# A change to a kernel

A Trainium2 kernel in Tile for eight cores. Each change is traced through the code before it is run; then its result is given, and at the end why.

## The reference

~~~python
import jax, jax.numpy as jnp
from jax import lax
import numpy as np
D_MODEL = 1024
BATCH = 1
SEQ = 2048
DEPTH = 1
HEAD_DIM = 64
N_HEADS = D_MODEL // HEAD_DIM
N_HEADS_A = N_HEADS // 2
N_KV_A = N_HEADS_A // 4
N_HEADS_B = N_HEADS - N_HEADS_A
N_KV_B = N_HEADS_B // 4
D_FF = 4 * D_MODEL
GRID_W = 64
BLOCK = 128
WINDOW = 128
N_BUCKETS = 32
MAX_DISTANCE = 128
ROPE_THETA = 10000.0
EPS = 1e-6
NEG_INF = -1e30
IN_WIDTHS = (N_HEADS_A * HEAD_DIM, N_KV_A * HEAD_DIM, N_KV_A * HEAD_DIM,
             N_HEADS_B * HEAD_DIM, N_KV_B * HEAD_DIM, N_KV_B * HEAD_DIM)
IN_TOTAL = sum(IN_WIDTHS)
kernel_name = "hybrid_axial_global_window_sink_encoder"
def rmsnorm(x, g):
    xf = x.astype(jnp.float32)
    y = xf * lax.rsqrt(jnp.mean(xf * xf, axis=-1, keepdims=True) + EPS)
    return (y * g.astype(jnp.float32)).astype(x.dtype)
def _rope_half(x, ang):
    cos = jnp.cos(ang).astype(x.dtype)
    sin = jnp.sin(ang).astype(x.dtype)
    x1, x2 = jnp.split(x, 2, axis=-1)
    return jnp.concatenate([x1 * cos - x2 * sin, x2 * cos + x1 * sin], axis=-1)
def axial_rope(x, row, col):
    half = HEAD_DIM // 2
    nf = half // 2
    freqs = ROPE_THETA ** (-jnp.arange(nf, dtype=jnp.float32) / nf)
    ang_r = row.astype(jnp.float32)[:, None] * freqs[None, :]
    ang_c = col.astype(jnp.float32)[:, None] * freqs[None, :]
    return jnp.concatenate([_rope_half(x[..., :half], ang_r),
                            _rope_half(x[..., half:], ang_c)], axis=-1)
def t5_bucket(rel):
    nb = N_BUCKETS // 2
    ret = (rel > 0).astype(jnp.int32) * nb
    n = jnp.abs(rel)
    max_exact = nb // 2
    nf = jnp.maximum(n, 1).astype(jnp.float32)
    large = max_exact + (jnp.log(nf / max_exact) / np.float32(np.log(MAX_DISTANCE / max_exact))
                         * (nb - max_exact)).astype(jnp.int32)
    large = jnp.minimum(large, nb - 1)
    return ret + jnp.where(n < max_exact, n, large)
def global_axial_gqa(q, k, v, gq, gk):
    bsz, s_len = q.shape[0], q.shape[1]
    rows = s_len // GRID_W
    row = jnp.repeat(jnp.arange(rows, dtype=jnp.int32), GRID_W)
    col = jnp.tile(jnp.arange(GRID_W, dtype=jnp.int32), rows)
    q = rmsnorm(q, gq).transpose(0, 2, 1, 3)
    k = rmsnorm(k, gk).transpose(0, 2, 1, 3)
    v = v.transpose(0, 2, 1, 3)
    q = axial_rope(q, row, col)
    k = axial_rope(k, row, col)
    grp = N_HEADS_A // N_KV_A
    nblk = s_len // BLOCK
    qb = jnp.moveaxis(q.reshape(bsz, N_KV_A, grp, nblk, BLOCK, HEAD_DIM), 3, 0)
    scale = HEAD_DIM ** -0.5
    def one_block(qblk):
        s = jnp.einsum('bkgqd,bksd->bkgqs', qblk, k).astype(jnp.float32) * scale
        p = jax.nn.softmax(s, axis=-1).astype(v.dtype)
        return jnp.einsum('bkgqs,bksd->bkgqd', p, v)
    o = lax.map(one_block, qb)
    return o.transpose(1, 0, 4, 2, 3, 5).reshape(bsz, s_len, N_HEADS_A * HEAD_DIM)
def window_sink_gqa(q, k, v, sink, rel_table):
    bsz, s_len = q.shape[0], q.shape[1]
    grp = N_HEADS_B // N_KV_B
    nblk = s_len // BLOCK
    span = 3 * BLOCK
    qb = jnp.moveaxis(q.transpose(0, 2, 1, 3).reshape(bsz, N_KV_B, grp, nblk, BLOCK, HEAD_DIM), 3, 0)
    pad = ((0, 0), (0, 0), (BLOCK, BLOCK), (0, 0))
    kp = jnp.pad(k.transpose(0, 2, 1, 3), pad)
    vp = jnp.pad(v.transpose(0, 2, 1, 3), pad)
    a = jnp.arange(BLOCK, dtype=jnp.int32)
    c = jnp.arange(span, dtype=jnp.int32)
    rel = c[None, :] - BLOCK - a[:, None]
    band = jnp.abs(rel) <= WINDOW
    bias = rel_table[t5_bucket(rel)]
    bias = bias.transpose(2, 0, 1).reshape(N_KV_B, grp, BLOCK, span).astype(jnp.float32)
    sink_l = sink.reshape(N_KV_B, grp, 1).astype(jnp.float32)
    scale = HEAD_DIM ** -0.5
    def one_block(args):
        qblk, n = args
        start = n * BLOCK
        kblk = lax.dynamic_slice_in_dim(kp, start, span, axis=2)
        vblk = lax.dynamic_slice_in_dim(vp, start, span, axis=2)
        kpos = start - BLOCK + c
        valid = band & ((kpos >= 0) & (kpos < s_len))[None, :]
        s = jnp.einsum('bkgqd,bksd->bkgqs', qblk, kblk).astype(jnp.float32) * scale + bias
        s = jnp.where(valid, s, NEG_INF)
        m = jnp.maximum(jnp.max(s, axis=-1), sink_l)
        p = jnp.exp(s - m[..., None])
        denom = jnp.sum(p, axis=-1) + jnp.exp(sink_l - m)
        w = (p / denom[..., None]).astype(vblk.dtype)
        return jnp.einsum('bkgqs,bksd->bkgqd', w, vblk)
    o = lax.map(one_block, (qb, jnp.arange(nblk, dtype=jnp.int32)))
    return o.transpose(1, 0, 4, 2, 3, 5).reshape(bsz, s_len, N_HEADS_B * HEAD_DIM)
def setup_float32(seed: int = 0) -> dict:
    key = jax.random.key(0)
    ks = jax.random.split(key, 16)
    f32 = jnp.float32
    def gain(k, shape):
        return 1.0 + 0.02 * jax.random.normal(k, shape, f32)
    return {
        "x": jax.random.normal(ks[0], (BATCH, SEQ, D_MODEL), f32),
        "w_in": jax.random.normal(ks[1], (DEPTH, D_MODEL, IN_TOTAL), f32) * D_MODEL ** -0.5,
        "w_o": jax.random.normal(ks[2], (DEPTH, D_MODEL, D_MODEL), f32) * D_MODEL ** -0.5,
        "g_pre_mix": gain(ks[3], (DEPTH, D_MODEL)),
        "g_post_mix": gain(ks[4], (DEPTH, D_MODEL)),
        "q_norm_a": gain(ks[5], (DEPTH, HEAD_DIM)),
        "k_norm_a": gain(ks[6], (DEPTH, HEAD_DIM)),
        "sink_b": 0.5 * jax.random.normal(ks[7], (DEPTH, N_HEADS_B), f32),
        "rel_bias": 0.5 * jax.random.normal(ks[8], (N_BUCKETS, N_HEADS_B), f32),
        "g_pre_ffn": gain(ks[9], (DEPTH, D_MODEL)),
        "w_ffn_up": jax.random.normal(ks[10], (DEPTH, D_MODEL, D_FF), f32) * D_MODEL ** -0.5,
        "w_ffn_down": jax.random.normal(ks[11], (DEPTH, D_FF, D_MODEL), f32) * D_FF ** -0.5,
        "g_post_ffn": gain(ks[12], (DEPTH, D_MODEL)),
    }
def reference_float32(x, w_in, w_o, g_pre_mix, g_post_mix, q_norm_a, k_norm_a, sink_b, rel_bias,
              g_pre_ffn, w_ffn_up, w_ffn_down, g_post_ffn):
    bsz, s_len, _ = x.shape
    split_idx = [int(i) for i in np.cumsum(IN_WIDTHS)[:-1]]
    for l in range(DEPTH):
        h = rmsnorm(x, g_pre_mix[l])
        proj = h @ w_in[l]
        qa, ka, va, qb, kb, vb = jnp.split(proj, split_idx, axis=-1)
        qa = qa.reshape(bsz, s_len, N_HEADS_A, HEAD_DIM)
        ka = ka.reshape(bsz, s_len, N_KV_A, HEAD_DIM)
        va = va.reshape(bsz, s_len, N_KV_A, HEAD_DIM)
        qb = qb.reshape(bsz, s_len, N_HEADS_B, HEAD_DIM)
        kb = kb.reshape(bsz, s_len, N_KV_B, HEAD_DIM)
        vb = vb.reshape(bsz, s_len, N_KV_B, HEAD_DIM)
        out_a = global_axial_gqa(qa, ka, va, q_norm_a[l], k_norm_a[l])
        out_b = window_sink_gqa(qb, kb, vb, sink_b[l], rel_bias)
        mix = jnp.concatenate([out_a, out_b], axis=-1) @ w_o[l]
        x = x + rmsnorm(mix, g_post_mix[l])
        h = rmsnorm(x, g_pre_ffn[l])
        u = jax.nn.relu(h @ w_ffn_up[l])
        f = (u * u) @ w_ffn_down[l]
        x = x + rmsnorm(f, g_post_ffn[l])
    return x
_drawn_inputs = setup_float32
def setup_float32(seed=0):
    import zlib
    import numpy as np
    out = dict(_drawn_inputs(seed))
    spreads = {}
    factors = {'g_post_mix': 10.369,
     'q_norm_a': 8.0,
     'k_norm_a': 8.0,
     'sink_b': 64.0,
     'g_pre_ffn': 37.899,
     'g_post_ffn': 59.894}
    for name, (base, spread) in spreads.items():
        noise = np.random.default_rng([zlib.crc32(name.encode()), seed]).standard_normal(out[name].shape)
        drawn = base * np.exp(spread * noise) if base else spread * noise
        out[name] = __import__('jax').numpy.asarray(drawn.astype(out[name].dtype))
    for name, factor in factors.items():
        out[name] = (out[name] * factor).astype(out[name].dtype)
    return out
def setup_inputs():
    return {k: jnp.asarray(v).astype(jnp.bfloat16) for k, v in setup_float32(0).items()}
def reference(**inputs):
    out = reference_float32(**{k: v.astype(jnp.float32) for k, v in inputs.items()})
    return jax.tree.map(lambda v: v.astype(jnp.bfloat16), out)
~~~

## The kernel

This version passes the check below.

~~~python
import numpy as np
import ml_dtypes
import concourse.bass as bass
import concourse.tile as tile
from concourse import mybir
from concourse.libnrt import PhysicalAddress
from concourse.replica_groups import get_dma_mask_from_physical, logical_to_physical_core_id
F32 = mybir.dt.float32
BF = mybir.dt.bfloat16
FH = mybir.dt.float16
AF = mybir.ActivationFunctionType
OP = mybir.AluOpType
AX = mybir.AxisListType
GROUPS = [list(range(8))]
EPS = 1e-6
NEG = -1e30
KSC = 256.0
TWO_KSC = float(np.array([KSC, KSC], np.float16).view(np.float32)[0])
WD_FREE = 2
def input_shard_spec():
    return {"x": (None, ("core_a", "core_b", "hbm"), None)}
def _rope_tables():
    freqs = 10000.0 ** (-np.arange(16, dtype=np.float64) / 16)
    s = np.arange(2048)
    ar = (s // 64)[:, None] * freqs[None, :]
    ac = (s % 64)[:, None] * freqs[None, :]
    c = np.concatenate([np.cos(ar), np.cos(ar), np.cos(ac), np.cos(ac)], 1)
    sn = np.concatenate([-np.sin(ar), np.sin(ar), -np.sin(ac), np.sin(ac)], 1)
    return np.stack([c, sn], 1).astype(np.float32)
def _bucket_onehot():
    e = np.zeros((33, 512), np.float32)
    i = np.arange(512)
    rel = i - 255
    n = np.abs(rel)
    nf = np.maximum(n, 1).astype(np.float32)
    large = 8 + (np.log(nf / np.float32(8)) / np.float32(np.log(16.0)) * 8).astype(np.int32)
    large = np.minimum(large, 15)
    b = (rel > 0) * 16 + np.where(n < 8, n, large)
    inb = n <= 128
    e[b[inb], i[inb]] = 1.0
    e[32, ~inb] = NEG
    return np.ascontiguousarray(e[:, ::-1]).astype(ml_dtypes.bfloat16)
def _edge_masks():
    m = np.zeros((8, 128, 2), np.float32)
    m[0, :, 0] = NEG
    m[7, :, 1] = NEG
    return m
KB = 1024
def kernel(tc, ins, outs):
    nc = tc.nc
    V, A, G, T, SY = nc.vector, nc.scalar, nc.gpsimd, nc.tensor, nc.sync
    out = outs[0]
    rope_d = nc.inline_tensor(_rope_tables(), name="rope_tab")
    oneh_d = nc.inline_tensor(_bucket_onehot(), name="bucket_oh")
    edge_d = nc.inline_tensor(_edge_masks(), name="edge_mask")
    vt_d = nc.dram_tensor("vt_scratch", [8, 512], BF)
    pid = nc.gpsimd.partition_id()
    with tc.sbuf_pool(name="pers", bufs=1) as pp, \
            tc.psum_pool(name="ps_s", bufs=1) as pss, \
            tc.psum_pool(name="ps_t", bufs=3) as pst, \
            tc.psum_pool(name="ps_v", bufs=1) as psv, \
            tc.sbuf_pool(name="work", bufs=2) as wk, \
            tc.sbuf_pool(name="map", bufs=1) as xp:
        cursor = [0]
        def xt(shape, dt, name, bufs=1, at=None):
            size = int(np.prod(shape[1:])) * (4 if dt == F32 else 2)
            size = (size + 31) // 32 * 32
            if at is None:
                at = cursor[0]
                cursor[0] += size * bufs
            return xp.tile(shape, dt, name=name, offset=at, bufs=bufs)
        turn = [0]
        def stile(slot=None):
            if slot is None:
                slot = turn[0]
                turn[0] = 1 - slot
            return pss.tile([128, 2, 512], F32, name=f"s{slot}", tag=f"s{slot}")
        def ttile(shape, dt=F32, name="t"):
            return pst.tile(shape, dt, name=name, tag="st")
        A.preload_act_table_set("natural_log_exp_and_others")
        x = pp.tile([128, 2, 1024], BF, name="x")
        idh = pp.tile([128, 128], FH, name="idh")
        idb = pp.tile([128, 128], BF, name="idb")
        flip = pp.tile([128, 128], BF, name="flip")
        idm = pp.tile([128, 128], BF, name="idm")
        gpm = pp.tile([128, 1024], BF, name="gpm")
        gff = pp.tile([128, 1024], BF, name="gff")
        gpf = pp.tile([128, 1024], BF, name="gpf")
        snk = pp.tile([128, 8], BF, name="snk")
        snkp = pp.tile([128, 4, 2], F32, name="snkp")
        nsnkp = pp.tile([128, 4, 2], F32, name="nsnkp")
        two = pp.tile([128, 1], F32, name="two")
        eps = pp.tile([128, 1], F32, name="eps")
        x1 = [pp.tile([128, 1024], F32, name=f"x1_{t}") for t in range(2)]
        u2 = [pp.tile([128, 32, 128], BF, name=f"u2_{t}") for t in range(2)]
        h2T = [pp.tile([128, 8, 128], BF, name=f"h2T_{t}") for t in range(2)]
        evA = xt([128, 8, 772], FH, "evA")
        QA0 = [xt([128, 4, 128], FH, f"QA0_{t}") for t in range(2)]
        QA1 = [xt([128, 4, 128], FH, f"QA1_{t}") for t in range(2)]
        Qb = [xt([128, 4, 128], BF, f"Qb_{t}") for t in range(2)]
        Mx = [xt([128, 4, 128], BF, f"Mx_{t}") for t in range(2)]
        stgB = xt([128, 2, 2, 128], BF, "stgB")
        hal = [xt([128, 2, 128], BF, f"hal{i}") for i in range(2)]
        BT = xt([128, 8, 5, 128], BF, "BT")
        att = [xt([128, 1024], BF, f"att_{t}") for t in range(2)]
        wo = xt([128, 8, 1024], BF, "wo")
        pbase = cursor[0]
        cursor[0] += 5 * KB + 3 * KB + 3 * KB
        ATT_END = cursor[0]
        def ptile(name="p"):
            return xp.tile([128, 512], BF, name=name, offset=pbase, bufs=5, tag="p")
        def petile(name="pe"):
            return xp.tile([128, 2, 384], BF, name=name, offset=pbase + 5 * KB, bufs=2, tag="pe")
        def pTtile(name="pT"):
            return xp.tile([128, 2, 3, 128], BF, name=name, offset=pbase + 8 * KB, bufs=2, tag="pT")
        win = xt([128, 8, 1536], BF, "win")
        xT = [xt([128, 8, 128], FH, f"xT{t}") for t in range(2)]
        g8 = xt([8, 128], BF, "g8")
        g8T = xt([128, 8], F32, "g8T")
        dg = [xt([128, 128], FH, f"dg{t}") for t in range(2)]
        stgV = xt([128, 260], FH, "stgV")
        stgK = xt([128, 256], FH, "stgK")
        rope = xt([128, 2, 2, 64], F32, "rope")
        gq = xt([128, 64], BF, "gq")
        gk = xt([128, 64], BF, "gk")
        gqs = xt([128, 64], BF, "gqs")
        gks = xt([128, 64], BF, "gks")
        edge = xt([128, 2], F32, "edge")
        oneh = xt([33, 512], BF, "oneh")
        taug = xt([33, 8], BF, "taug")
        taup = xt([33, 8], BF, "taup")
        vts = xt([8, 512], BF, "vts")
        warm = xt([128, 512], BF, "warm")
        junk = xt([128, 2, 1024], BF, "junk")
        CQ = xt([128, 2, 64], F32, "CQ")
        SQ = xt([128, 2, 8, 64], F32, "SQ")
        CK = xt([128, 2, 64], F32, "CK")
        SK = xt([128, 2, 2, 64], F32, "SK")
        kr = xt([128, 2, 128], FH, "kr")
        kvb = xt([128, 2, 256], BF, "kvb")
        qbr = xt([128, 2, 4, 2, 64], BF, "qbr")
        qr = xt([128, 2, 4, 2, 64], FH, "qr")
        q1 = xt([128, 512], F32, "q1")
        sqf = xt([128, 2, 512], F32, "sqf")
        raf = xt([128, 2, 512], F32, "raf")
        rbf = xt([128, 2, 512], F32, "rbf")
        sqk = xt([128, 2, 128], F32, "sqk")
        rak = xt([128, 2, 128], F32, "rak")
        rbk = xt([128, 2, 128], F32, "rbk")
        ss = xt([128, 2], F32, "ss")
        rx = xt([128, 2], F32, "rx")
        EARLY_END = cursor[0]
        EN = mybir.EngineType
        order = tc.manual_schedule(engines={EN.PE, EN.Pool, EN.DVE, EN.Activation, EN.SP})
        order.__enter__()
        xin = ins["x"][0].rearrange("(t p) d -> p t d", p=128)
        wv = ins["w_in"][0].rearrange("(k p) f -> p k f", p=128)
        SY.dma_start(out=x[:, 0, :], in_=xin[:, 0, :])
        SY.dma_start(out=g8[:], in_=ins["g_pre_mix"][0].rearrange("(k p) -> k p", p=128))
        SY.dma_start(out=x[:, 1, :], in_=xin[:, 1, :])
        SY.dma_start(out=taug[0:32, :], in_=ins["rel_bias"][:, :])
        SY.dma_start(out=oneh[:], in_=oneh_d[:, :])
        for k in (0, 4):
            SY.dma_start(out=win[:, k:k + 4, 0:256], in_=wv[:, k:k + 4, 512:768])
        SY.dma_start(out=gk[:], in_=ins["k_norm_a"][0].partition_broadcast(128))
        SY.dma_start(out=gq[:], in_=ins["q_norm_a"][0].partition_broadcast(128))
        SY.dma_start(out=win[:, :, 512:1024], in_=wv[:, :, 0:512])
        SY.dma_start(out=win[:, :, 256:512], in_=wv[:, :, 1280:1536])
        def make_ident(dst, base, step, fill=1.0):
            G.memset(dst[:], 0.0)
            G.affine_select(out=dst[:], in_=dst[:], compare_op=OP.not_equal, fill=fill,
                            base=base, pattern=[[step, 128]], channel_multiplier=1)
        make_ident(idh, 0, -1)
        make_ident(idb, 0, -1)
        V.memset(warm[:], 0.0)
        V.memset(eps[:], EPS)
        V.memset(taug[32:33, :], 1.0)
        V.memset(two[:].bitcast(FH), KSC)
        A.copy(evA[64:128, :, 0:256].bitcast(F32), two[64:128].unsqueeze(2).to_broadcast([64, 8, 128]))
        V.memset(evA[0:64, :, 256:512].bitcast(F32), TWO_KSC)
        V.memset(stgV[:].bitcast(BF), 1.0)
        G.dma_start(out=rope[:], in_=rope_d[bass.ds(pid * 256, 256), :, :].rearrange("(t p) a d -> p t a d", p=128))
        G.dma_start(out=edge[:], in_=edge_d[bass.ds(pid, 1), :, :].rearrange("o p a -> (o p) a"))
        G.dma_start(out=snk[:], in_=ins["sink_b"][0].partition_broadcast(128))
        make_ident(flip, -127, 1)
        def clear(t):
            G.memset(QA0[t][64:128], 0.0)
            G.memset(QA1[t][0:64], 0.0)
            G.memset(Mx[t][:], 0.0)
        def warm_up(n):
            wps = ttile([128, 512], name="wps")
            for i in range(n):
                T.matmul(wps[:], lhsT=warm[:, 0:128], rhs=warm[:], start=True, stop=True)
        def rstd(dst, ssq, n):
            A.activation(dst, ssq, AF.Ln, bias=eps[:], scale=1.0 / n)
            A.activation(dst, dst, AF.Exp, scale=-0.5)
        exch = tc.collective(replica_groups=GROUPS, shared_outs=[hal[0][:], hal[1][:], evA[:]], sems=3)
        cc = exch.__enter__()
        G.tensor_copy(taup[:].rearrange("k (g s) -> k g s", s=2), taug[:].rearrange("k (s g) -> k g s", s=2))
        warm_up(8)
        A.activation(junk[:, 0], x[:, 0, :], AF.Square, accum_out=ss[:, 0:1])
        V.scalar_tensor_tensor(out=junk[:, 1], in0=x[:, 1, :], scalar=1.0, in1=x[:, 1, :], op0=OP.mult, op1=OP.mult,
                               accum_out=ss[:, 1:2])
        pg = ttile([128, 8], BF, name="pg")
        T.transpose(pg[:], g8[:], idb[0:8, 0:8])
        warm_up(3)
        for t in range(2):
            rstd(rx[:, t:t + 1], ss[:, t:t + 1], 1024)
            V.tensor_scalar(dg[t][:], idh[:], rx[:, t:t + 1], None, OP.mult)
        V.tensor_copy(g8T[:], pg[:])
        def bias_rows():
            pvt = ttile([8, 512])
            T.matmul(pvt[:], lhsT=taup[:], rhs=oneh[:], start=True, stop=True)
            A.copy(vts[:], pvt[:])
            SY.dma_start(out=vt_d[:, :], in_=vts[:])
            SY.dma_start(out=win[:, 0:4, 1024:1536], in_=wv[:, 0:4, 768:1280])
        def load_bias(E, h):
            return (E.dma_start(out=BT[:, h:h + 4, 1:3, :],
                                in_=bass.AP(vt_d, h * 512 + 1, [[1, 128], [512, 4], [1, 256]])),
                    E.dma_start(out=BT[:, h:h + 4, 4, :],
                                in_=bass.AP(vt_d, h * 512 + 257, [[1, 128], [512, 4], [1, 128]])))
        for t in range(2):
            for hf in range(2):
                pt = ttile([128, 4, 128])
                for k in range(4):
                    kk = hf * 4 + k
                    T.matmul(pt[:, k, :], lhsT=x[:, t, kk * 128:(kk + 1) * 128], rhs=dg[t][:], start=True, stop=True)
                V.tensor_tensor(xT[t][:, hf * 4:hf * 4 + 4, :], pt[:],
                                g8T[:, hf * 4:hf * 4 + 4].unsqueeze(2).to_broadcast([128, 4, 128]), OP.mult)
            if t == 0:
                bias_rows()
        def proj(ps, c0, w):
            for t, k in [(t, k) for t in range(2) for k in range(8)]:
                T.matmul(ps[:, t, 0:w], lhsT=xT[t][:, k, :], rhs=win[:, k, c0:c0 + w], start=k == 0, stop=k == 7)
        def proj1(ps, t, c0, ks):
            for k in ks:
                T.matmul(ps, lhsT=xT[t][:, k, :], rhs=win[:, k, c0:c0 + 512], start=k == 0, stop=k == 7)
        def swap_g(dst, g):
            for b in range(2):
                G.tensor_copy(dst[:].rearrange("p (a b c) -> p a b c", b=2, c=16)[:, :, b, :],
                              g[:].rearrange("p (a b c) -> p a b c", b=2, c=16)[:, :, 1 - b, :])
        swap_g(gks, gk)
        G.tensor_tensor(CK[:], rope[:, :, 0, :], gk[:].unsqueeze(1).to_broadcast([128, 2, 64]), OP.mult)
        for h in range(2):
            G.tensor_tensor(SK[:, :, h, :], rope[:, :, 1, :], gks[:].unsqueeze(1).to_broadcast([128, 2, 64]), OP.mult)
        swap_g(gqs, gq)
        G.tensor_scalar_mul(gq[:], gq[:], 0.125)
        G.tensor_scalar_mul(gqs[:], gqs[:], 0.125)
        G.tensor_tensor(CQ[:], rope[:, :, 0, :], gq[:].unsqueeze(1).to_broadcast([128, 2, 64]), OP.mult)
        def sin_q(t):
            G.tensor_tensor(SQ[:, t], rope[:, t, 1, :].unsqueeze(1).to_broadcast([128, 8, 64]),
                            gqs[:].unsqueeze(1).to_broadcast([128, 8, 64]), OP.mult)
        sin_q(0)
        pka = ttile([128, 2, 128])
        proj(pka, 0, 128)
        A.activation(sqk[:], pka[:], AF.Square)
        warm_up(2)
        psq0 = psv.tile([128, 512], F32, name="psq0", tag="pv")
        proj1(psq0[:], 0, 512, range(8))
        ms = wk.tile([128, 4], F32, name="msk")
        V.tensor_reduce(ms[:], sqk[:].rearrange("p t (h d) -> p (t h) d", d=64), AX.X, OP.add)
        rsk = wk.tile([128, 4], F32, name="rsk")
        rstd(rsk[:], ms[:], 64)
        V.tensor_tensor(rak[:].rearrange("p t (h d) -> p t h d", d=64), pka[:].rearrange("p t (h d) -> p t h d", d=64),
                        CK[:].unsqueeze(2).to_broadcast([128, 2, 2, 64]), OP.mult)
        for b in range(2):
            V.tensor_tensor(rbk[:].rearrange("p t (g b c) -> p t g b c", b=2, c=16)[:, :, :, b, :],
                            pka[:].rearrange("p t (g b c) -> p t g b c", b=2, c=16)[:, :, :, 1 - b, :],
                            SK[:].rearrange("p t h (a b c) -> p t (h a) b c", b=2, c=16)[:, :, :, b, :], OP.mult)
        V.tensor_tensor(rak[:], rak[:], rbk[:], OP.add)
        V.tensor_tensor(kr[:].rearrange("p t (h d) -> p (t h) d", d=64), rak[:].rearrange("p t (h d) -> p (t h) d", d=64),
                        rsk[:].unsqueeze(2).to_broadcast([128, 4, 64]), OP.mult)
        pk = ttile([128, 2, 128], FH)
        for t in range(2):
            T.transpose(pk[:, t, :], kr[:, t, :], idh[:])
        staged = A.copy(stgK[:], pk[:].rearrange("p t c -> p (t c)"))
        A.activation(sqf[:, 0], psq0[:], AF.Square)
        iA = 0
        for s in range(2):
            lo = s * 64
            iA += cc.remote_dma_broadcast_einops(evA[lo:lo + 64, :, s * 256:(s + 1) * 256], stgK[lo:lo + 64],
                                                 remote_sem=cc.sems[1], repeat="R p f -> S p R f")
        def after(inst, dep):
            tc.add_manual_dep(inst.ins, dep.ins.name,
                              mybir.DependencyInfo(mybir.DependencyClass.Sync, mybir.DependencyReason.DATA),
                              reason="bulk load behind the gather")
        after(SY.dma_start(out=win[:, 4:8, 1024:1536], in_=wv[:, 4:8, 768:1280]), staged)
        load_bias(SY, 0)
        ps = stile()
        proj(ps, 128, 384)
        def left_edge(h):
            V.tensor_scalar(BT[:, h:h + 4, 3, :], BT[:, h:h + 4, 4, :], edge[:, 0:1], None, OP.add)
        ms = [wk.tile([128, 8], F32, name="ms") for t in range(2)]
        rs = [wk.tile([128, 8], F32, name="rs") for t in range(2)]
        def rope_q(E, t, q, between=None):
            E.tensor_tensor(raf[:, t].rearrange("p (h d) -> p h d", d=64), q.rearrange("p (h d) -> p h d", d=64),
                            CQ[:, t].unsqueeze(1).to_broadcast([128, 8, 64]), OP.mult)
            for b in range(2):
                E.tensor_tensor(rbf[:, t].rearrange("p (g b c) -> p g b c", b=2, c=16)[:, :, b, :],
                                q.rearrange("p (g b c) -> p g b c", b=2, c=16)[:, :, 1 - b, :],
                                SQ[:, t].rearrange("p h (a b c) -> p (h a) b c", b=2, c=16)[:, :, b, :], OP.mult)
            if between:
                between()
            E.tensor_tensor(raf[:, t], raf[:, t], rbf[:, t], OP.add)
        def norm_q(E, t):
            E.tensor_tensor(qr[:, t].rearrange("p g s d -> p s g d"),
                            raf[:, t].rearrange("p (s g d) -> p s g d", s=2, d=64),
                            rs[t][:].rearrange("p (s g) -> p s g", s=2).unsqueeze(3).to_broadcast([128, 2, 4, 64]),
                            OP.mult)
        def qa_place(t, gs, copy):
            pq = ttile([128, len(gs), 128], FH)
            for g in gs:
                T.transpose(pq[:, g - gs[0], :], qr[:, t, g].rearrange("p s d -> p (s d)"), idh[:])
            copy(QA0[t][0:64, gs[0]:gs[-1] + 1, :], pq[0:64])
            copy(QA1[t][64:128, gs[0]:gs[-1] + 1, :], pq[64:128])
        def qb_place(t):
            pq = ttile([128, 4, 128], BF)
            for g in range(4):
                T.transpose(pq[:, g, :], qbr[:, t, g].rearrange("p s d -> p (s d)"), idb[:])
            A.copy(Qb[t][:], pq[:])
        def qb_scale(t, ps):
            A.activation(qbr[:, t].rearrange("p g s d -> p s g d"),
                         ps.rearrange("p (s g d) -> p s g d", s=2, d=64), AF.Copy, scale=0.125)
        def mean0():
            V.tensor_reduce(ms[0][:], sqf[:, 0].rearrange("p (h d) -> p h d", d=64), AX.X, OP.add)
            rstd(rs[0][:], ms[0][:], 64)
        rope_q(V, 0, psq0[:], mean0)
        norm_q(V, 0)
        A.copy(kvb[:], ps[:, :, 128:384])
        A.copy(stgV[:].bitcast(BF).rearrange("p (t s d) -> p t s d", s=2, d=65)[:, :, :, 0:64],
               ps[:, :, 0:128].rearrange("p t (s d) -> p t s d", d=64))
        psb0, psq1 = stile()[:, 0, :], stile()[:, 0, :]
        proj1(psb0, 0, 1024, range(4))
        pk = ttile([128, 2, 2, 128])
        for t in range(2):
            T.matmul(pk[:, 1 - t, 0, :], lhsT=kvb[:, t, 0:128], rhs=flip[:], start=True, stop=True)
        for t in range(2):
            T.matmul(pk[:, 1 - t, 1, :], lhsT=flip[:], rhs=kvb[:, t, 128:256], start=True, stop=True)
        edges = A.copy(stgB[:], pk[:])
        for d in load_bias(SY, 4):
            after(d, edges)
        G.tensor_copy(snkp[:], snk[:].rearrange("p (s g) -> p g s", s=2))
        G.tensor_scalar_mul(nsnkp[:], snkp[:], -1.0)
        make_ident(idm, 0, -1, -1.0 / KSC)
        clear(0)
        clear(1)
        for arm in tc.SwitchCoreId([mybir.EngineType.Pool]):
            rank = arm.logical % 8
            phys = [logical_to_physical_core_id(arm.logical - rank + r, arm.node_id_4) for r in range(8)]
            for side, peer in ((0, (rank + 1) % 8), (1, (rank + 7) % 8)):
                pa = PhysicalAddress.from_phys(phys[peer])
                cc.remote_dma(hal[side][:], stgB[:, side], remote_sem=cc.sems[0], pid=pa.pnc, routing_id=pa.rid,
                              dma_engine_mask=get_dma_mask_from_physical(phys[rank], phys[peer]))
        for arm in tc.SwitchCoreId([mybir.EngineType.Pool]):
            rank = arm.logical % 8
            phys = [logical_to_physical_core_id(arm.logical - rank + r, arm.node_id_4) for r in range(8)]
            total = sum(bin(get_dma_mask_from_physical(phys[p], phys[rank])).count("1")
                        for p in ((rank + 1) % 8, (rank + 7) % 8))
            cc.wait_inc(cc.sems[0], total, acquire=[hal[0][:], hal[1][:]], expected_ns=3000)
        iV = cc.remote_dma_broadcast_einops(evA[:, :, 512:772], stgV[:], remote_sem=cc.sems[2], repeat="R p f -> S p R f")
        cc.wait_inc(cc.sems[1], iA, acquire=[evA[:, :, 0:512]])
        arrived = cc.wait_inc(cc.sems[2], iV, acquire=[evA[:, :, 512:772]])
        exch.__exit__(None, None, None)
        sin_q(1)
        qa_place(0, (0, 1), V.tensor_copy)
        qa_place(0, (2, 3), A.copy)
        proj1(psq1, 1, 512, range(4))
        sq8 = sqf[:, 1].rearrange("p (h d) -> p h d", d=64)
        def second_q():
            A.copy(q1[:], psq1)
            rope_q(G, 1, q1[:])
            G.tensor_tensor(sqf[:, 1], q1[:], q1[:], OP.mult)
            w = 32
            while w:
                G.tensor_tensor(sq8[:, :, 0:w], sq8[:, :, 0:w], sq8[:, :, w:2 * w], OP.add)
                w //= 2
        def norm1():
            rstd(rs[1][:], sq8[:, :, 0], 64)
            norm_q(G, 1)
        late = []
        def late_qb(n):
            if not late:
                late.append(psv.tile([128, 512], F32, name="psb1", tag="pv"))
            for k in range(len(late) - 1, len(late) - 1 + n):
                proj1(late[0][:], 1, 1024, (k,))
                late.append(k)
            if len(late) == 9:
                qb_scale(1, late[0][:])
        def kv_b(blk):
            return hal[0] if blk == 0 else hal[1] if blk == 3 else stgB[:, 2 - blk]
        after(SY.dma_start(out=wo[:], in_=ins["w_o"][0].rearrange("(k p) f -> p k f", p=128)), arrived)
        after(SY.dma_start(out=gpm[:], in_=ins["g_post_mix"][0].partition_broadcast(128)), arrived)
        after(SY.dma_start(out=gff[:], in_=ins["g_pre_ffn"][0].partition_broadcast(128)), arrived)
        evA_bf = evA[:].bitcast(BF)
        def v_of(kt, s):
            c = 512 + (kt % 2) * 130 + s * 65
            return evA_bf[:, kt // 2, c:c + 65]
        bst = {}
        def b_front(t, g, slot=None):
            if g == 0:
                bst[t] = (wk.tile([128, 8, 64], F32, name="bo", bufs=1),
                          wk.tile([128, 4, 2], F32, name="nmb"), wk.tile([128, 4, 2], F32, name="dnb"))
            pv, nm, dn = bst[t]
            sb = stile(slot)
            own, far = (slice(0, 256), slice(256, 384)) if t == 0 else (slice(128, 384), slice(0, 128))
            if t == 0:
                for s in range(2):
                    T.matmul(sb[:, s, 0:384], lhsT=idb[:], rhs=BT[:, g * 2 + s, 1:4, :],
                             start=True, stop=False, skip_group_check=True)
            for s in range(2):
                lo = s * 64
                T.matmul(sb[:, s, own], lhsT=Qb[t][lo:lo + 64, g, :], rhs=stgB[lo:lo + 64, :, 0, :],
                         start=t == 1, stop=t == 1, skip_group_check=True)
            for s in range(2):
                lo = s * 64
                T.matmul(sb[:, s, far], lhsT=Qb[t][lo:lo + 64, g, :], rhs=hal[t][lo:lo + 64, 0, :],
                         start=t == 1, stop=True, skip_group_check=True)
            mx = wk.tile([128, 2], F32, name="mxb")
            if t == 0:
                V.tensor_reduce(mx[:], sb[:, :, 0:384], AX.X, OP.max)
                V.scalar_tensor_tensor(out=nm[:, g, :], in0=mx[:], scalar=-1.0, in1=nsnkp[:, g, :],
                                       op0=OP.mult, op1=OP.min)
            else:
                sf = [sb[:, s, 0:384].rearrange("p (b c) -> p b c", b=3) for s in range(2)]
                for s in range(2):
                    V.tensor_tensor_reduce(out=sf[s], in0=sf[s], in1=BT[:, g * 2 + s, 0:5:2, :], scale=1.0,
                                           scalar=snkp[:, g, s:s + 1], op0=OP.add, op1=OP.max,
                                           accum_out=mx[:, s:s + 1])
                V.tensor_scalar(nm[:, g, :], mx[:], -1.0, None, OP.mult)
            pe = petile()
            for s in range(2):
                A.activation(pe[:, s, :], sb[:, s, 0:384], AF.Exp, bias=nm[:, g, s:s + 1],
                             accum_out=dn[:, g, s:s + 1])
            bst[t, g] = pe
            if g == 3:
                es = wk.tile([128, 4, 2], F32, name="esb")
                G.tensor_tensor(es[:], snkp[:], nm[:], OP.add)
                A.activation(es[:], es[:], AF.Exp)
                G.tensor_tensor(dn[:], dn[:], es[:], OP.add)
        def b_turn(t, g):
            pe = bst[t, g]
            pt = ttile([128, 2, 3, 128], BF)
            for s in range(2):
                for b in range(3):
                    T.transpose(pt[:, s, b, :], pe[:, s, b * 128:(b + 1) * 128], idb[:])
            pT = pTtile()
            (V.tensor_copy if t else A.copy)(pT[:], pt[:])
            bst[t, g] = pT
        def b_pv(t, g):
            bo, nm, dn = bst[t]
            pT = bst[t, g]
            pv = ttile([128, 2, 64])
            for s in range(2):
                for b in range(3):
                    T.matmul(pv[:, s, :], lhsT=pT[:, s, b, :], rhs=kv_b(t + 2 - b)[:, 1, s * 64:(s + 1) * 64],
                             start=(s == 0 and b == 0), stop=(s == 1 and b == 2), skip_group_check=True)
            (V.tensor_copy if t else A.copy)(bo[:, g * 2:g * 2 + 2, :], pv[:])
            if g < 3:
                return
            rec = wk.tile([128, 8], F32, name="recb")
            V.reciprocal(rec[:], dn[:].rearrange("p g s -> p (g s)"))
            for s in range(2):
                G.tensor_tensor(att[t][:, 512 + s * 256:768 + s * 256].rearrange("p (g d) -> p g d", d=64),
                                bo[:].rearrange("p (g s) d -> p g s d", s=2)[:, :, s, :],
                                rec[:].rearrange("p (g s) -> p g s", s=2)[:, :, s].unsqueeze(2).to_broadcast([128, 4, 64]),
                                OP.mult)
        mxs = {}
        def s_chunk(t, u, i, single=False, slot=None):
            if i == 0:
                mxs[t, u] = wk.tile([128, 2, 2, 4], F32, name="mxc")
            mxc = mxs[t, u]
            gi, c = divmod(i, 4)
            g = u * 2 + gi
            if single:
                sp = [psv.tile([128, 512], F32, name="sv", tag="pv")[:], ttile([128, 512])[:]]
            else:
                both = stile(slot)
                sp = [both[:, 1 - s, :] for s in range(2)]
            T.matmul(sp[0], lhsT=QA0[t][0:64, g, :], rhs=evA[0:64, 2 * c:2 * c + 2, 0:256],
                     start=True, stop=True)
            T.matmul(sp[1], lhsT=QA1[t][64:128, g, :], rhs=evA[64:128, 2 * c:2 * c + 2, 256:512],
                     start=True, stop=True)
            if single:
                for s in range(2):
                    V.tensor_reduce(mxc[:, gi, 1 - s, c:c + 1], sp[s], AX.X, OP.max)
            else:
                V.tensor_reduce(mxc[:, gi, :, c:c + 1], both[:], AX.X, OP.max)
            if i < 7:
                return
            gs = slice(u * 2, u * 2 + 2)
            V.tensor_reduce(Mx[t][:, gs, 0:65:64], mxc[:], AX.X, OP.max)
        def s_place(t, u):
            gs = slice(u * 2, u * 2 + 2)
            pr = ttile([128, 2, 128])
            for gi in range(2):
                T.matmul(pr[:, gi, :], lhsT=Mx[t][:, u * 2 + gi, :], rhs=idm[:], start=True, stop=True)
            A.copy(QA0[t][64:65, gs, :], pr[64:65])
            A.copy(QA1[t][0:1, gs, :], pr[0:1])
        ps_ = {}
        def st_step(t, u, kt):
            gs = slice(u * 2, u * 2 + 2)
            st = ttile([128, 512])
            r, b = kt // 2, (kt % 2) * 128
            T.matmul(st[:, 0:256], lhsT=evA[:, r, b:b + 128], rhs=QA0[t][:, gs, :],
                     start=True, stop=True)
            T.matmul(st[:, 256:512], lhsT=evA[:, r, 256 + b:384 + b], rhs=QA1[t][:, gs, :],
                     start=True, stop=True)
            p = ptile()
            A.activation(p[:], st[:], AF.Exp)
            ps_[t, u, kt] = p
        def pv_step(t, u, kt):
            if kt == 0:
                ps_[t, u] = psv.tile([128, 4, 65], F32, name="pva", tag="pv")
            pv, p = ps_[t, u], ps_[t, u, kt]
            for j in range(4):
                T.matmul(pv[:, j, :], lhsT=p[:, j * 128:(j + 1) * 128], rhs=v_of(kt, j // 2),
                         start=(kt == 0 and j == 0), stop=(kt == 15 and j == 3), skip_group_check=True)
            if kt < 15:
                return
            gs = slice(u * 2, u * 2 + 2)
            rec = wk.tile([128, 2, 2], F32, name="reca")
            V.reciprocal(rec[:], pv[:].rearrange("p (s g) d -> p s g d", s=2)[:, :, :, 64])
            V.tensor_tensor(att[t][:, 0:512].rearrange("p (s g d) -> p s g d", s=2, d=64)[:, :, gs, :],
                            pv[:].rearrange("p (s g) d -> p s g d", s=2)[:, :, :, 0:64],
                            rec[:].unsqueeze(3).to_broadcast([128, 2, 2, 64]), OP.mult)
        LAG = 3
        def soft(unit, extra):
            for kt in range(16 + LAG):
                if kt < 16:
                    st_step(*unit, kt)
                for e in extra.get(kt, ()):
                    e()
                if kt >= LAG:
                    pv_step(*unit, kt - LAG)
        def plan(*parts):
            d = {}
            for kt, fn, *args in parts:
                d.setdefault(kt, []).append(lambda fn=fn, args=args: fn(*args))
            return d
        mixs = {}
        def mix_turn(t, half):
            if t not in mixs:
                mixs[t] = wk.tile([128, 8, 128], BF, name="aT", bufs=1)
            aT = mixs[t]
            pt = ttile([128, 4, 128], BF)
            for k in range(4):
                T.transpose(pt[:, k, :], att[t][:, (half * 4 + k) * 128:(half * 4 + k + 1) * 128], idb[:])
            V.tensor_copy(aT[:, half * 4:half * 4 + 4, :], pt[:])
        def mix_mm(t, ks):
            if ks[0] == 4:
                mixs[t, 0] = stile(0 if t == 0 else 1)
            aT, ps = mixs[t], mixs[t, 0]
            for k in ks:
                for n in range(2):
                    T.matmul(ps[:, n, :], lhsT=aT[:, k, :], rhs=wo[:, k, n * 512:(n + 1) * 512],
                             start=k == 4, stop=k == 3)
        def mix_norm(t):
            psf_ = mixs[t, 0][:].rearrange("p n c -> p (n c)")
            jk = wk.tile([128, 1024], BF, name="jk", bufs=1)
            s2 = wk.tile([128, 1], F32, name="s2")
            A.activation(jk[:], psf_, AF.Square, accum_out=s2[:])
            rs = wk.tile([128, 1], F32, name="rs1")
            rstd(rs[:], s2[:], 1024)
            tmp = wk.tile([128, 1024], F32, name="tmp", bufs=1)
            V.scalar_tensor_tensor(out=tmp[:], in0=psf_, scalar=rs[:], in1=gpm[:], op0=OP.mult, op1=OP.mult)
            V.tensor_tensor(x1[t][:], tmp[:], x[:, t, :], OP.add)
        def mix_norm2(t):
            jk2 = wk.tile([128, 1024], BF, name="jk", bufs=1)
            s3 = wk.tile([128, 1], F32, name="s3")
            if t == 0:
                V.scalar_tensor_tensor(out=jk2[:], in0=x1[t][:], scalar=1.0, in1=x1[t][:], op0=OP.mult, op1=OP.mult,
                                       accum_out=s3[:])
            else:
                A.activation(jk2[:], x1[t][:], AF.Square, accum_out=s3[:])
            rs2 = wk.tile([128, 1], F32, name="rs2")
            rstd(rs2[:], s3[:], 1024)
            mixs[t, 1] = h2 = wk.tile([128, 1024], BF, name="h2", bufs=1)
            V.scalar_tensor_tensor(out=h2[:], in0=x1[t][:], scalar=rs2[:], in1=gff[:], op0=OP.mult, op1=OP.mult)
        def mix_h2T(t):
            h2 = mixs[t, 1]
            pt = ttile([128, 8, 128], BF)
            for k in range(8):
                T.transpose(pt[:, k, :], h2[:, k * 128:(k + 1) * 128], idb[:])
            V.tensor_copy(h2T[t][:], pt[:])
        ups = {}
        def up_piece(t, q, f, slot=None):
            if f == 0:
                ups[t, q] = stile(slot)
            ps = ups[t, q]
            ff = q * 8 + f
            for k in range(8):
                T.matmul(ps[:, f // 4, (f % 4) * 128:(f % 4 + 1) * 128],
                         lhsT=wup[ff // 4][:, k, (f % 4) * 128:(f % 4 + 1) * 128], rhs=h2T[t][:, k, :],
                         start=k == 0, stop=k == 7)
            if f == 7:
                r = wk.tile([128, 8, 128], BF, name="r")
                A.activation(r[:], ps[:].rearrange("p a (f c) -> p (a f) c", f=4), AF.Relu)
                V.tensor_tensor(u2[t][:, q * 8:(q + 1) * 8, :], r[:], r[:], OP.mult)
        def up_block(t, q, slot=None):
            for f in range(8):
                up_piece(t, q, f, slot)
        def ffn_down(t, between=None):
            if t == 0:
                ps = stile()
                parts = [(0, ps[:, 0, :]), (512, ps[:, 1, :])]
                order = [(n, ff) for ff in range(32) for n in range(2)]
            else:
                last = psv.tile([128, 512], F32, name="last", tag="pv")
                parts = [(0, stile()[:, 0, :]), (512, stile()[:, 0, 0:256]), (768, last[:, 0:256])]
                order = [(n, ff) for n in range(3) for ff in range(32)]
            for i, (n, ff) in enumerate(order):
                if i == 48 and between:
                    between()
                c, ps = parts[n]
                T.matmul(ps, lhsT=u2[t][:, ff, :], rhs=wdn[ff // 4][:, ff % 4, c:c + ps.shape[-1]],
                         start=ff == 0, stop=ff == 31)
            return parts
        def tail(t, parts):
            fg = [wk.tile([128, 512], F32, name=f"fg{n}", bufs=1) for n in range(2)]
            jk = wk.tile([128, 1024], BF, name="jk", bufs=1)
            s2 = [wk.tile([128, 1], F32, name=f"s2t{n}") for n in range(len(parts))]
            for n, (c, ps) in enumerate(parts):
                w = ps.shape[-1]
                A.activation(jk[:, c:c + w], ps, AF.Square, accum_out=s2[n][:])
                V.tensor_tensor(fg[c // 512][:, c % 512:c % 512 + w], ps, gpf[:, c:c + w], OP.mult)
            sm = s2[0]
            for n in range(1, len(parts)):
                nxt = wk.tile([128, 1], F32, name=f"sm{n}")
                G.tensor_tensor(nxt[:], sm[:], s2[n][:], OP.add)
                sm = nxt
            rs = wk.tile([128, 1], F32, name="rs1")
            rstd(rs[:], sm[:], 1024)
            o = [wk.tile([128, 512], BF, name=f"o{n}") for n in range(2)]
            for n in range(2):
                V.scalar_tensor_tensor(out=o[n][:], in0=fg[n][:], scalar=rs[:],
                                       in1=x1[t][:, n * 512:(n + 1) * 512], op0=OP.mult, op1=OP.add)
            return o
        wdv = ins["w_ffn_down"][0].rearrange("(f p) d -> p f d", p=128)
        s_chunk(0, 0, 0, True)
        proj1(psb0, 0, 1024, range(4, 8))
        qb_scale(0, psb0)
        left_edge(0)
        s_chunk(0, 0, 1, True)
        qb_place(0)
        s_chunk(0, 0, 2, True)
        proj1(psq1, 1, 512, range(4, 8))
        second_q()
        b_front(0, 0)
        b_front(0, 1)
        left_edge(4)
        s_chunk(0, 0, 3, True)
        b_turn(0, 0)
        b_front(0, 2)
        b_turn(0, 1)
        b_pv(0, 0)
        s_chunk(0, 0, 4, True)
        b_front(0, 3)
        s_chunk(0, 0, 5, False, 1)
        b_turn(0, 2)
        b_pv(0, 1)
        late_qb(3)
        s_chunk(0, 0, 6, False, 1)
        s_chunk(0, 0, 7, False, 0)
        late_qb(2)
        b_turn(0, 3)
        norm1()
        late_qb(3)
        turn[0] = 1
        s_chunk(0, 1, 0)
        s_place(0, 0)
        b_pv(0, 2)
        s_chunk(0, 1, 1)
        b_pv(0, 3)
        G.tensor_scalar(BT[:, :, 0, :], BT[:, :, 1, :], edge[:, 1:2], None, OP.add)
        order.__exit__(None, None, None)
        order = tc.manual_schedule(engines={EN.PE, EN.Pool})
        order.__enter__()
        soft((0, 0), plan((2, qa_place, 1, (0, 1, 2, 3), A.copy), (9, qb_place, 1), *[(2 * j - 3, s_chunk, 0, 1, j) for j in range(2, 8)],
                          (13, s_chunk, 1, 0, 0), (15, s_chunk, 1, 0, 1), (17, s_place, 0, 1)))
        wuv = ins["w_ffn_up"][0].rearrange("(k p) f -> p k f", p=128)
        wup = []
        for q in range(8):
            w = xt([128, 8, 512], BF, f"wup{q}", at=ATT_END + q * 8 * KB)
            after(SY.dma_start(out=w[:], in_=wuv[:, :, q * 512:(q + 1) * 512]), arrived)
            wup.append(w)
        after(SY.dma_start(out=gpf[:], in_=ins["g_post_ffn"][0].partition_broadcast(128)), arrived)
        soft((0, 1), plan(*[(2 * j - 3, s_chunk, 1, 0, j) for j in range(2, 8)], (12, mix_turn, 0, 1),
                          (13, s_chunk, 1, 1, 0), (15, s_chunk, 1, 1, 1), (17, s_place, 1, 0)))
        soft((1, 0), plan((0, s_chunk, 1, 1, 2, False, 0), (1, mix_turn, 0, 0),
                          *[(2 * j - 5, s_chunk, 1, 1, j, False, 1) for j in range(3, 8)],
                          (2, mix_mm, 0, (4, 5)), (4, mix_mm, 0, (6, 7)), (6, mix_mm, 0, (0, 1)),
                          (8, mix_mm, 0, (2, 3)), (9, mix_norm, 0), (13, s_place, 1, 1), (14, mix_norm2, 0)))
        soft((1, 1), plan((5, mix_h2T, 0),
                          *[(k, b_front, 1, g, 1) for g, k in enumerate((2, 6, 9, 12))],
                          *[(k, b_turn, 1, g) for g, k in enumerate((6, 9, 12, 15))],
                          *[(k, b_pv, 1, g) for g, k in enumerate((8, 11, 14, 17))],
                          *[(f + 6, up_piece, 0, 0, f, 0) for f in range(8)],
                          *[(f + 14, up_piece, 0, 1, f, 0) for f in range(5)]))
        up_piece(0, 1, 5)
        up_piece(0, 1, 6)
        mix_turn(1, 1)
        mix_turn(1, 0)
        up_piece(0, 1, 7)
        mix_mm(1, (4, 5, 6, 7, 0, 1, 2, 3))
        mix_norm(1)
        mix_norm2(1)
        turn[0] = 0
        wdn = []
        for c in range(8):
            at = ATT_END + 64 * KB + c * 8 * KB if c < WD_FREE else (c - WD_FREE) * 8 * KB
            w = xt([128, 4, 1024], BF, f"wdn{c}", at=at)
            after(SY.dma_start(out=w[:], in_=wdv[:, c * 4:(c + 1) * 4, :]), arrived)
            wdn.append(w)
        for q in (2, 3):
            up_block(0, q)
        o0 = tail(0, ffn_down(0, lambda: mix_h2T(1)))
        for q in range(4):
            up_block(1, q)
        o1 = tail(1, ffn_down(1))
        order.__exit__(None, None, None)
        SIDES = (range(1, 4), range(4, 8))
        recv = [[[xt([128, len(rs_), 512], BF, f"recv{t}{n}{i}", at=ATT_END + t * 16 * KB + n * 8 * KB + i * 3 * KB)
                  for i, rs_ in enumerate(SIDES)] for n in range(2)] for t in range(2)]
        ov = out[0].rearrange("(r t p) (n c) -> t n p r c", t=2, p=128, n=2)
        bufs = [b[:] for rt in recv for rn in rt for b in rn]
        with tc.collective(replica_groups=GROUPS, shared_outs=bufs, sems=8) as cc:
            for t, o in enumerate((o0, o1)):
                for arm in tc.SwitchCoreId([EN.Pool]):
                    rank = arm.logical % 8
                    phys = [logical_to_physical_core_id(arm.logical - rank + r, arm.node_id_4) for r in range(8)]
                    masks = [get_dma_mask_from_physical(p, phys[0]) for p in phys]
                    if rank:
                        pa = PhysicalAddress.from_phys(phys[0])
                        i = int(rank >= 4)
                        for n in range(2):
                            cc.remote_dma(recv[t][n][i][:, rank - SIDES[i][0], :], o[n][:],
                                          remote_sem=cc.sems[4 * t + 2 * n + i],
                                          pid=pa.pnc, routing_id=pa.rid, dma_engine_mask=masks[rank])
                    else:
                        if t == 0:
                            cc.wait_entry_barrier(synchronizes=bufs)
                        for n in range(2):
                            for i, rs_ in enumerate(SIDES):
                                cc.wait_inc(cc.sems[4 * t + 2 * n + i], sum(bin(masks[r]).count("1") for r in rs_),
                                            acquire=[recv[t][n][i][:]])
                for arm in tc.SwitchCoreId([EN.SP]):
                    if arm.logical % 8 == 0:
                        for n in range(2):
                            SY.dma_start(out=ov[t, n][:, 0, :], in_=o[n][:])
                        for n in range(2):
                            SY.dma_start(out=ov[t, n][:, 1:4], in_=recv[t][n][0][:])
                            SY.dma_start(out=ov[t, n][:, 4:8], in_=recv[t][n][1][:])
~~~

## The check

Each version is built for the chip and then run in the instruction-level simulator with its race detector on. The run must end, and the outputs must be finite and agree with the reference within bounds. A version can fail by a data race, a semaphore race, a deadlock, NaN or inf, wrong values, a read of memory that it has not written, or a refusal by the build. The simulator fills memory that was never written with NaN and refuses most reads of bytes that still belong to an earlier tile. Tile gives a tile its slot at its first write; tiles of one tag take their slots in the order in which the code first writes them, while other ready work may be reordered; a deadlock over slots is found when the kernel is built.

## Change 1, to the kernel above

~~~diff
--- before.py
+++ after.py
@@ -149,6 +149,8 @@
         rbk = xt([128, 2, 128], F32, "rbk")
         ss = xt([128, 2], F32, "ss")
         rx = xt([128, 2], F32, "rx")
+        QN = xt([128, 1, 128], FH, "QN")
+        half = [xt([128, 512], F32, f"half{i}") for i in range(2)]
         EARLY_END = cursor[0]
         EN = mybir.EngineType
         order = tc.manual_schedule(engines={EN.PE, EN.Pool, EN.DVE, EN.Activation, EN.SP})
@@ -273,8 +275,8 @@
         pk = ttile([128, 2, 128], FH)
         for t in range(2):
             T.transpose(pk[:, t, :], kr[:, t, :], idh[:])
+        A.activation(sqf[:, 0], psq0[:], AF.Square)
         staged = A.copy(stgK[:], pk[:].rearrange("p t c -> p (t c)"))
-        A.activation(sqf[:, 0], psq0[:], AF.Square)
         iA = 0
         for s in range(2):
             lo = s * 64
@@ -313,6 +315,7 @@
                 T.transpose(pq[:, g - gs[0], :], qr[:, t, g].rearrange("p s d -> p (s d)"), idh[:])
             copy(QA0[t][0:64, gs[0]:gs[-1] + 1, :], pq[0:64])
             copy(QA1[t][64:128, gs[0]:gs[-1] + 1, :], pq[64:128])
+            return pq
         def qb_place(t):
             pq = ttile([128, 4, 128], BF)
             for g in range(4):
@@ -362,7 +365,9 @@
         arrived = cc.wait_inc(cc.sems[2], iV, acquire=[evA[:, :, 512:772]])
         exch.__exit__(None, None, None)
         sin_q(1)
-        qa_place(0, (0, 1), V.tensor_copy)
+        pq = qa_place(0, (0, 1), V.tensor_copy)
+        A.activation(QN[0:64], pq[0:64, 0:1], AF.Copy, scale=-1.0)
+        A.activation(QN[64:128], pq[64:128, 0:1], AF.Copy, scale=-1.0)
         qa_place(0, (2, 3), A.copy)
         proj1(psq1, 1, 512, range(4))
         sq8 = sqf[:, 1].rearrange("p (h d) -> p h d", d=64)
@@ -466,7 +471,7 @@
                                 OP.mult)
         mxs = {}
         def s_chunk(t, u, i, single=False, slot=None):
-            if i == 0:
+            if (t, u) not in mxs:
                 mxs[t, u] = wk.tile([128, 2, 2, 4], F32, name="mxc")
             mxc = mxs[t, u]
             gi, c = divmod(i, 4)
@@ -487,8 +492,29 @@
                 V.tensor_reduce(mxc[:, gi, :, c:c + 1], both[:], AX.X, OP.max)
             if i < 7:
                 return
-            gs = slice(u * 2, u * 2 + 2)
-            V.tensor_reduce(Mx[t][:, gs, 0:65:64], mxc[:], AX.X, OP.max)
+            s_max(t, u)
+        def s_pair(t, u, gi, i):
+            if (t, u) not in mxs:
+                mxs[t, u] = wk.tile([128, 2, 2, 4], F32, name="mxc")
+                G.memset(mxs[t, u][:], -3.0e38)
+            mxc = mxs[t, u]
+            g = u * 2 + gi
+            tiles = []
+            for s, lo, Q in ((0, 0, QA0), (1, 64, QA1)):
+                a, b = ttile([128, 512]), psv.tile([128, 512], F32, name="sv", tag="pv")
+                K = [evA[lo:lo + 64, c * 2:c * 2 + 2, s * 256:(s + 1) * 256] for c in (2 * i, 2 * i + 1)]
+                T.matmul(a[:], lhsT=Q[t][lo:lo + 64, g, :], rhs=K[0], start=True, stop=False)
+                T.matmul(a[:], lhsT=QN[lo:lo + 64, g, :], rhs=K[1], start=False, stop=True)
+                T.matmul(b[:], lhsT=Q[t][lo:lo + 64, g, :], rhs=K[1], start=True, stop=True)
+                A.activation(half[s][:], a[:], AF.Relu)
+                tiles.append(b)
+            for s in range(2):
+                V.tensor_tensor_reduce(out=half[s][:], in0=tiles[s][:], in1=half[s][:], scale=1.0, scalar=-3.0e38,
+                                       op0=OP.add, op1=OP.max, accum_out=mxc[:, gi, 1 - s, i:i + 1])
+            if gi == 1 and i == 1:
+                s_max(t, u)
+        def s_max(t, u):
+            V.tensor_reduce(Mx[t][:, u * 2:u * 2 + 2, 0:65:64], mxs[t, u][:], AX.X, OP.max)
         def s_place(t, u):
             gs = slice(u * 2, u * 2 + 2)
             pr = ttile([128, 2, 128])
@@ -636,26 +662,24 @@
                                        in1=x1[t][:, n * 512:(n + 1) * 512], op0=OP.mult, op1=OP.add)
             return o
         wdv = ins["w_ffn_down"][0].rearrange("(f p) d -> p f d", p=128)
-        s_chunk(0, 0, 0, True)
+        s_pair(0, 0, 0, 0)
         proj1(psb0, 0, 1024, range(4, 8))
         qb_scale(0, psb0)
         left_edge(0)
-        s_chunk(0, 0, 1, True)
+        s_pair(0, 0, 0, 1)
         qb_place(0)
-        s_chunk(0, 0, 2, True)
         proj1(psq1, 1, 512, range(4, 8))
         second_q()
         b_front(0, 0)
         b_front(0, 1)
         left_edge(4)
-        s_chunk(0, 0, 3, True)
+        s_chunk(0, 0, 4, True)
         b_turn(0, 0)
         b_front(0, 2)
         b_turn(0, 1)
         b_pv(0, 0)
-        s_chunk(0, 0, 4, True)
+        s_chunk(0, 0, 5, True)
         b_front(0, 3)
-        s_chunk(0, 0, 5, False, 1)
         b_turn(0, 2)
         b_pv(0, 1)
         late_qb(3)
~~~

### Trace

1. Hunks in order.
 - New map tiles: `QN` [128,1,128] FH and `half` (two [128,512] F32), placed before `EARLY_END`.
 - `A.activation(sqf[:, 0], psq0[:], AF.Square)` moves ahead of `staged = A.copy(stgK...)`.
 - `qa_place` returns `pq`; two ScalarE copies with scale -1 fill `QN` from `pq[.., 0:1]`.
 - `s_chunk` allocates `mxc` on `(t, u) not in mxs`; the final reduce becomes `s_max`.
 - New `s_pair` uses tags `st` and `pv`, `half`, and a Pool memset of `mxc`.
 - The call list replaces chunks 0 to 3 by two `s_pair` calls, moves chunk 4 up, and makes chunk 5 single.

2. Space. `QN` is 256 bytes and `half` 4096. Summing the `xt` sizes, ATT_END is 64576. The early tiles end 68576 bytes above it before the change and 72928 after. The later `wdn` tiles with `c < WD_FREE` reach ATT_END + 80 KiB = 81920, so the map peak stays at 146496 bytes. The new tiles lie under `wdn0` (65536 to 73728), which already overlapped `rbk`, `ss` and `rx`. Its DMA gains only a wait for the releases of `QN` and `half`, whose last uses come in the second `s_pair`. Nothing there waits for `wdn0`.

3. The moved Square. ScalarE now waits for `psq0` before the copy to `stgK`. PE issues `proj1(psq0...)` before the `kr` transposes, and neither depends on `staged`. The broadcast still reads `stgK` after its writer. No circle forms.

4. `QN`. Its source `pq` is [128,2,128], written by two transposes. Index 0:1 is g=0, so both sides are [64,1,128]. Partitions 0:64 hold s=0 and 64:128 hold s=1, matching `QN[lo:lo + 64, g, :]`. Negation is exact in fp16. Is index g in range? `g = u * 2 + gi`, and both calls pass u=0, gi=0, so g=0 only.
 Could ScalarE collide with VectorE, which copies the same `pq` bank? The Trainium skill's PSUM page says that even two reads by different engines in one bank and quadrant collide. Both access one Tile tensor, and Tile serializes any same-bank pair of engines within a tensor, so a wait stands between them. The slot is held until the `QN` reads finish, because a release depends on all accessors.

5. `s_pair` slots. For s=0, `a1` takes an `st` slot and `b1` the only `pv` slot. For s=1, `a2` takes another `st` slot and `b2` wants `pv` again, while `b1` is read only in the later loop. Does PE block for ever at `b2`?
 PE's order is a1, a1, b1, a2, a2, b2. b2 needs the release of b1, hence the first `tensor_tensor_reduce`. That one needs b1 (earlier on PE), `half[0]` (Relu of a1, earlier on PE and first of the two Relus on ScalarE), and the memset of `mxc`. VectorE has nothing queued ahead of it that reads b2; the second reduce comes after it. The memset follows `sin_q(1)` and the exchange waits on Pool, none of which needs this PE work. The order on each engine therefore admits b1, reduce 0, b2, reduce 1; PE pauses and resumes.
 The first b1 needs `psq0` released, whose readers are the Square and `rope_q(V, 0, ...)`, all earlier. The `st` ring has three slots, and a1 and a2 replace older tiles whose readers are already queued. In the second call b1 waits for reduce 1 of the first call, again earlier on VectorE.

6. Accumulation. `a` gets `start=True, stop=False` with Q and K[0], then `start=False, stop=True` with QN and K[1]. Both write the same 512 columns and 128 partitions of one bank, and PE writes land in issue order. By the PSUM page the first clears the bits and sets those of its columns, and the second adds. The result is s0 - s1. Another group open meanwhile is `psq1`, in an `s0` tile and so in another bank. The row tiles (lo 0 and 64) never write one live tile: a1 and a2 are separate tiles, and b2 comes only after VectorE has read b1.

7. Values. Relu(s0 - s1) + s1 = max(s0, s1) up to fp32 rounding. For i=0, c is 0 and 1; for i=1, c is 2 and 3, so ranks 0 to 7 are covered. The reduce takes the max of the sums from -3e38 and writes `mxc[:, 0, 1 - s, i]`, the same reversed side index as in `s_chunk`. Columns 2 and 3 of gi=0 keep the memset value and lose every max. For gi=1, calls 4, 5, 6 and 7 fill c=0..3, and i=7 calls `s_max`. All 16 entries are written before it reads them. The maximum is then rounded to bf16 as before and only shifts both numerator and denominator of the softmax, so extra fp32 rounding is harmless.

8. Name and allocation. Could the later unit (0,1), started by `s_chunk(0, 1, 0)`, find no `mxc`? Its key is absent, so it allocates, and its eight chunks write all columns; (1,0) and (1,1) likewise start with chunk 0. The `half` argument of `mix_turn` shadows the list only locally.

9. Engine legality. `tensor_tensor_reduce` has in0 in PSUM and in1 in SBUF, so one PSUM input, within the VectorE rule. Output and in1 are the identical SBUF pattern, element by element, with two sources and fp32. The skill's perf-mode page leaves that form at 1x, without the split halves of a 2-port mode. The constant initial value is a float where the other call passes an AP; a VectorE scalar operand may be an immediate or [P,1]. The memset is on SBUF, which Pool may write. Relu sits in every table set by the ScalarE page.

10. Reuse of `half`. Relu of the second call writes `half[0]` after the first reduce has read and rewritten it, and Tile adds that wait. ScalarE's `qb_scale` comes between and needs only `psb0` from PE, after b2. No reduce waits for `qb_scale`.

11. Chunk 5 as single takes `pv` and `st`. Its predecessor chunk 4 released `pv` after its VectorE reduces, and `late_qb(3)` takes `pv` only after those of chunk 5. The `s1` slot it no longer uses goes from `b_front(0, 2)` to chunk 6. The `turn` counter is untouched, since chunk 5 passed an explicit slot.

12. Weighing. No fault has been met. The riskiest access is the second write of tag `pv` inside `s_pair` while the first tile is unread in code order; it closes because the s=0 `V.tensor_tensor_reduce` depends on nothing after b1 except the independent a1 and memset paths. The remaining doubt is the float `scalar`. A pass is expected.

Verdict before the run: it passes the check (chance of passing: 86 in 100).

### Result

The version passed the check.

## Why change 1 passed

A near version produced NaN or inf:

~~~text
concourse.bass_interp.WorkerFailure: Worker process crashed during simulation: 2 (exit code 1), 4 (exit code 1), 6 (exit code 1)
Worker 2 raised bass_rust.NonfiniteError: dt.float32@t_2348_set:[[512, 128], [1, 512]]_acted has 1 nonfinite elements, 0.00152587890625%
(The other workers' errors are in this exception's `raised`, and on stderr.)
~~~

From that version to this one:

~~~diff
--- before.py
+++ after.py
@@ -511,5 +511,5 @@
             for s in range(2):
                 V.tensor_tensor_reduce(out=half[s][:], in0=tiles[s][:], in1=half[s][:], scale=1.0, scalar=-3.0e38,
-                                       op0=OP.add, op1=OP.max, accum_out=mxc[:, gi, s, i:i + 1])
+                                       op0=OP.add, op1=OP.max, accum_out=mxc[:, gi, 1 - s, i:i + 1])
             if gi == 1 and i == 1:
                 s_max(t, u)
~~~

The easiest thing to break was the side index of `accum_out=mxc[:, gi, 1 - s, i:i + 1]`. `s_max` puts side 0 of `mxc` in column 0 of `Mx` and side 1 in column 64 (`0:65:64`). `s_place` transposes this and copies row 64 into `QA0` (`pr[64:65]`) and row 0 into `QA1` (`pr[0:1]`). So `QA0`, the s=0 queries, takes its shift from side 1, and `QA1` from side 0. `1 - s` matches that; this rule comes from the code.

The near version wrote `s` instead, so for tile 0, g=0 each of the two heads was shifted by the other head's maximum. Scores a row's own maximum would bound can then exceed the borrowed one, and `A.activation(p[:], st[:], AF.Exp)` overflows. The message fits: a float32 tensor of 128 by 512, from a tile named `t`, marked acted, with 1 nonfinite element of 65536 (0.0015%). It likely names the `st` tile under that Exp; it does not name the instruction.

The other risk, tag `pv` taken again for s=1 before the s=0 reduce is written, holds because that reduce needs nothing later on PE than b1.

On a chip. No chip run of this version is shown, and a pass in the simulator leaves that open.

The trace in hindsight. The forecast was right. Step 7 decided it with "the same reversed side index as in `s_chunk`"; it did not follow that index through `s_max` and `s_place`, where the reason lies.

Step 5 is loose in "the exchange waits on Pool" if it means the `cc.wait_inc` markers: with no `block_collective` such a marker itself executes nothing and holds no engine; this core's later accesses to the acquired buffers wait. The deadlock argument stands without it.

Step 10 is too broad in "No reduce waits for `qb_scale`": ScalarE issues the Relus of the second `s_pair` after `qb_scale`, so the reduces of that call do wait for it. No circle forms, because `qb_scale` needs only `psb0` matmuls that PE issues before the second call.

The recounted figures agree: 64576, 68576, 72928 and 146496 bytes. The result settles the doubt over the float `scalar` and the slot order of `pv`. No step rested on left-out lines.

To carry over. When a change adds a second producer of per-head maxima, follow its side index through the reduce, the transpose and the row copies to the query operand that each maximum shifts, because a swapped side can still be finite until the Exp overflows.
